# A change to a kernel

A Trainium2 kernel in raw Bass. Each change is traced through the code before it is run; then its result is given, and at the end why.

## The inputs

From the reference program:

~~~python
D_MODEL = 1024
BATCH = 1
SEQ = 256
DEPTH = 1
SC_WIDTH = D_MODEL
CONV_K = 3
GMLP_WIDTH = D_MODEL
GMLP_GROUPS = 8
GMLP_GROUP_DIM = GMLP_WIDTH // GMLP_GROUPS
CHUNK = 128
N_EXPERTS = 32
TOP_K = 4
D_FF = D_MODEL
SWIGLU_LIMIT = 7.0
SWIGLU_ALPHA = 1.702
MOE_BLOCK = 256
NORM_EPS = 1e-6
D_IN = 3 * SC_WIDTH + 2 * GMLP_WIDTH + 2 * D_MODEL
kernel_name = "hybrid_conv_gmlp_moe_adaln_trunk"
_drawn_inputs = setup_inputs
def setup_inputs(seed: int = 0) -> dict:
    key = jax.random.key(seed)
    ks = jax.random.split(key, 19)
    def nrm(k, shape, std):
        return jax.random.normal(k, shape, jnp.float32) * std
    return {
        "x": nrm(ks[0], (BATCH, SEQ, D_MODEL), 1.0),
        "c": nrm(ks[1], (BATCH, D_MODEL), 1.0),
        "w_ada": nrm(ks[2], (DEPTH, D_MODEL, 6 * D_MODEL), 0.5 * D_MODEL ** -0.5),
        "b_ada": nrm(ks[3], (DEPTH, 6 * D_MODEL), 0.1),
        "norm_mix_g": 1.0 + nrm(ks[4], (DEPTH, D_MODEL), 0.05),
        "w_in": nrm(ks[5], (DEPTH, D_MODEL, D_IN), D_MODEL ** -0.5),
        "conv_w": nrm(ks[6], (DEPTH, CONV_K, SC_WIDTH), CONV_K ** -0.5),
        "w_spatial": nrm(ks[7], (DEPTH, GMLP_GROUPS, CHUNK, CHUNK), CHUNK ** -0.5),
        "b_spatial": 1.0 + nrm(ks[8], (DEPTH, GMLP_GROUPS, CHUNK), 0.1),
        "ln_v_g": 1.0 + nrm(ks[9], (DEPTH, GMLP_WIDTH), 0.05),
        "w_out": nrm(ks[10], (DEPTH, D_MODEL, D_MODEL), D_MODEL ** -0.5),
        "norm_ffn_g": 1.0 + nrm(ks[11], (DEPTH, D_MODEL), 0.05),
        "router_w": nrm(ks[12], (DEPTH, D_MODEL, N_EXPERTS), D_MODEL ** -0.5),
        "router_b": nrm(ks[13], (DEPTH, N_EXPERTS), 0.01),
        "w_gate_up": nrm(ks[14], (DEPTH, N_EXPERTS, D_MODEL, 2 * D_FF), D_MODEL ** -0.5),
        "b_gate_up": nrm(ks[15], (DEPTH, N_EXPERTS, 2 * D_FF), 0.02),
        "w_down": nrm(ks[16], (DEPTH, N_EXPERTS, D_FF, D_MODEL), D_FF ** -0.5),
        "b_down": nrm(ks[17], (DEPTH, N_EXPERTS, D_MODEL), 0.02),
        "final_norm_g": 1.0 + nrm(ks[18], (D_MODEL,), 0.05),
    }
def setup_inputs(seed=0):
    import zlib
    import numpy as np
    out = dict(_drawn_inputs(seed))
    spreads = {}
    factors = {'b_spatial': 3.601, 'ln_v_g': 6.097, 'router_b': 11.754, 'b_gate_up': 8.0, 'b_down': 8.0}
    for name, (base, spread) in spreads.items():
        noise = np.random.default_rng([zlib.crc32(name.encode()), seed]).standard_normal(out[name].shape)
        drawn = base * np.exp(spread * noise) if base else spread * noise
        out[name] = __import__('jax').numpy.asarray(drawn.astype(out[name].dtype))
    for name, factor in factors.items():
        out[name] = (out[name] * factor).astype(out[name].dtype)
    return out
~~~

## The kernel

This version passes the check below. Parts that the changes do not touch are left out, as marked.

~~~python
import concourse.bass as bass
from concourse import mybir
from contextlib import ExitStack
def hybrid_trunk(nc, x_in, c_in, w_ada, b_ada, norm_mix_g, w_in, conv_w, w_spatial, b_spatial, ln_v_g,
                 w_out, norm_ffn_g, router_w, router_b, w_gate_up, b_gate_up, w_down, b_down,
                 final_norm_g, out):
    f32r = mybir.dt.float32r
    f32, i32, u32, bf16 = mybir.dt.float32, mybir.dt.int32, mybir.dt.uint32, mybir.dt.bfloat16
    ALU, ACT, AX = mybir.AluOpType, mybir.ActivationFunctionType, mybir.AxisListType
    ds = bass.ds
    P = 128
    DEPTH, D, D_IN = w_in.shape
    T = x_in.shape[1]
    E = router_w.shape[2]
    FF = w_down.shape[2]
    NG = w_spatial.shape[1]
    TOP_K = 4
    LIMIT, ALPHA, EPS = 7.0, 1.702, 1e-6
    TA = T // P
    KT = D // P
    HALF = 512
    NH = D // HALF
    CAP = 32
    MAXR = T // CAP
    NQ = P // CAP
    QC = D // NQ
# ... lines 27 to 29 left out
    QW = HALF // P
    assert DEPTH == 1 and T == 2 * P and D == 2 * HALF and FF == D and NG == KT and E == 32
    SC_X, SC_B, SC_C, U_, V_, GATE_A, GATE_B = range(7)
# ... lines 33 to 37 left out
    SPLITS = 2
# ... lines 39 to 45 left out
    split_units = [n for n, u in enumerate(units) if u[0] != "ada"]
# ... lines 47 to 50 left out
    with ctx:
        def sb(name, shape, dt=f32):
            return ctx.enter_context(nc.sbuf_tensor(name, shape, dt))
        def sem(name):
            return ctx.enter_context(nc.semaphore(name))
# ... lines 56 to 69 left out
        hT = sb("hT", [P, KT, T])
        mT = sb("mT", [P, KT, T])
        x_sb = sb("x_sb", [P, TA, D])
        HV = sb("HV", [P, TA, D])
        mod = sb("mod", [P, 3, HALF])
        EW = sb("EW", [P, 3 * HALF])
        b_gu = sb("b_gu", [P, HALF])
        ident = sb("ident", [P, P])
        iota = sb("iota", [P, CAP])
        pos = sb("pos", [P, TA, E])
        wts = sb("wts", [P, TA, E])
        cols = sb("cols", [P, 5 * KT])
        stat = sb("stat", [P, 64])
# ... lines 83 to 85 left out
        accA = tmp[:, 0:D].rearrange("p (t n) -> p t n", n=T)
        accB = tmp[:, D:2 * D].rearrange("p (t n) -> p t n", n=T)
        accC = tmp[:, 2 * D:3 * D].rearrange("p (t n) -> p t n", n=T)
        ws_nat = tmp[:, 0:D].rearrange("p (g s) -> p g s", g=NG)
        bs_all = tmp[:, 3 * D:4 * D].rearrange("p (g t) -> p g t", g=NG)
# ... lines 91 to 98 stand in the diff
        rb = late[:, 7 * P + E:7 * P + 2 * E]
        cT = late[:, 7 * P + 2 * E:7 * P + 2 * E + KT]
        shm = late[:, 7 * P + 2 * E + KT:7 * P + 2 * E + 2 * KT]
        scm = late[:, 7 * P + 2 * E + 2 * KT:7 * P + 2 * E + 3 * KT]
        sig = late[:, 8 * P:8 * P + HALF]
        stmp = late[:, 8 * P + HALF:8 * P + 2 * HALF]
        junk = [tmp[:, D:2 * D], tmp[:, 2 * D:3 * D]]
# ... lines 106 to 123 stand in the diff
            return slot(n, 2).rearrange("p (k n) -> p k n", k=KT)[:, rows_, :]
        PAIRS = SLOTS // 2
        GATE, UP, DOWN = range(3)
        TURN = PAIRS
# ... lines 128 to 134 left out
        S = work[:, 0:256].rearrange("p (a s) -> p a s", a=TA)
        Sw = work[:, 256:512].rearrange("p (a s) -> p a s", a=TA)
        SwT = work[:, 512:512 + T]
        hg = work[:, 768:768 + QC]
        hTg = work[:, 1024:1024 + QC].rearrange("p (q s) -> p q s", q=KQ)
        actT = work[:, 1280:1280 + QC].rearrange("p (q s) -> p q s", q=KQ)
        wts4 = work[:, 1280:1280 + TA * P].rearrange("p (a n) -> p a n", a=TA)
        sel = work[:, 1536:1536 + P].rearrange("p (j s) -> p j s", j=4)
        work2 = hT[:, :, :].rearrange("p k t -> p (k t)")
        yw = work2[:, 0:QC]
        yr = work2[:, QC:2 * QC]
        yp = work2[:, 2 * QC:2 * QC + PARTS * QC // 2].bitcast(bf16).rearrange("p (m n) -> p m n", m=PARTS)
        ST = work2[:, 4 * QC:4 * QC + T // 2].bitcast(bf16)
        gs, sg, ua = EW[:, 0:QC], EW[:, HALF:HALF + QC], EW[:, 2 * HALF:2 * HALF + QC]
        gfin = slot(block_slot(3 * (E - 2) + UP))[:, 0:D]
# ... lines 150 to 155 stand in the diff
        s_slot = [sem(f"s_slot{n}") for n in range(RING)]
        ada_used = sem("ada_used"); split_h = sem("split_h"); split_l = sem("split_l")
        c_ident = sem("c_ident"); c_iota = sem("c_iota"); c_late = sem("c_late"); pool_step = sem("pool_step")
        ws_masked = sem("ws_masked")
        dve_step = sem("dve_step")
        act_step = sem("act_step")
# ... lines 162 to 170 left out
        sec_act = sem("sec_act")
        sec_dve = sem("sec_dve")
        sp_done = sem("sp_done"); sp_used = sem("sp_used"); m_sum = sem("m_sum"); mh_ready = sem("mh_ready"); m_ready = sem("m_ready")
        hh_ready = sem("hh_ready"); hl_ready = sem("hl_ready")
# ... lines 175 to 181 stand in the diff
        wT_ready = sem("wT_ready"); table_ready = sem("table_ready"); y_zero = sem("y_zero"); pos_moved = sem("pos_moved"); over_ready = sem("over_ready")
        y_open = sem("y_open"); dn_zero = sem("dn_zero"); yw_ready = sem("yw_ready"); st_ready = sem("st_ready"); y_cut = sem("y_cut"); y_rest = sem("y_rest")
        s_block = [[sem(f"s_block{r}{q}") for q in range(4)] for r in range(PAIRS)]
        s_ready = sem("s_ready"); sw_ready = sem("sw_ready"); sel_ready = sem("sel_ready")
        gathered = sem("gathered"); hg_ready = sem("hg_ready"); hTg_done = sem("hTg_done")
# ... lines 187 to 196 left out
        out_v = w_out[0].rearrange("(k p) n -> p k n", p=P)
        gu_v = w_gate_up[0].rearrange("e (q k p) n -> e q p k n", k=2, p=P)
        dn_v = w_down[0].rearrange("e (q k p) n -> e q p k n", k=2, p=P)
        SS, VAR, STD, RST = 0, 4, 6, 8
# ... lines 201 to 206 stand in the diff
            return dve_order.index((h, s, b)) + 1
        act_order = [(h, s, b) for h in range(NH) for s in SECTIONS if s in (SC_C, GATE_A, U_, GATE_B) for b in range(2)]
        def act_bank(h, s, b):
            return act_order.index((h, s, b)) + 1
# ... lines 211 to 219 left out
        def part_of(t, c):
            k = KT // SPLITS
# ... lines 222 to 224 left out
        def _(sp):
            sp.dma_start(rows[4 * KT:5 * KT, :], c_in[0].rearrange("(k p) -> k p", p=P)).then_inc(s_rows, 16)
            sp.dma_start(rows[0:KT, :], norm_mix_g[0].rearrange("(k p) -> k p", p=P)).then_inc(s_rows, 16)
            sp.dma_start(rows[KT:4 * KT, :], conv_w[0].rearrange("j (k p) -> (j k) p", p=P)).then_inc(s_rows, 16)
            sp.dma_start(x_sb[:, :, :], x_in[0].rearrange("(a p) n -> p a n", p=P)).then_inc(s_x, 16)
            for n, (kind, s, h) in enumerate(units):
                if n >= RING:
                    m = n - RING
                    if m in ada_units:
                        sp.wait_ge(ada_used, ada_units.index(m) + 1)
                    else:
                        sp.wait_ge(split_l, SPLITS * (split_units.index(m) + 1))
# ... lines 237 to 243 left out
                if n == split_units[0]:
                    k = KT // SPLITS
                    sp.dma_start(dst[:, 0:k, :], src[:, 0:k, :]).then_inc(s_first, 16)
                    sp.dma_start(dst[:, k:KT, :], src[:, k:KT, :]).then_inc(s_slot[n % RING], 16)
                else:
                    sp.dma_start(dst, src).then_inc(s_slot[n % RING], 16)
                if n == split_units[1]:
                    sp.dma_start(ws_nat, w_spatial[0].rearrange("g t s -> t g s")).then_inc(s_ws, 16)
                    sp.dma_start(bs_all, b_spatial[0].partition_broadcast(P)).then_inc(s_bs, 16)
                    sp.dma_start(lng, ln_v_g[0].partition_broadcast(P)).then_inc(s_lng, 16)
                if n == split_units[3]:
                    for j in range(4):
                        sp.dma_start(mod[32 * j:32 * j + 32, 1:3, :], ba[j][1:3].partition_broadcast(32)).then_inc(s_bada_rest, 16)
                if n == split_units[5]:
                    gf = norm_ffn_g[0].rearrange("(j n) -> j n", j=NH)
                    for j in range(NH):
                        sp.dma_start(gffn[32 * j:32 * j + 32, :], gf[j].partition_broadcast(32)).then_inc(s_gffn, 16)
                    sp.dma_start(rw, router_w[0].rearrange("(k p) e -> p k e", p=P)).then_inc(s_rw, 16)
                    sp.dma_start(rb, router_b[0].partition_broadcast(P)).then_inc(s_rw, 16)
                    sp.dma_start(b_gu[:, :], b_gate_up[0].rearrange("e (j n) -> (e j) n", j=4)).then_inc(s_bgu, 16)
                    sp.wait_ge(cols_ready, 1)
                    sp.dma_start(b_dn[0:E, :], b_down[0]).then_inc(s_bdn, 16)
            def load(b, e, qs=range(4)):
                src = (gu_v[e, :, :, :, 0:FF], gu_v[e, :, :, :, FF:2 * FF], dn_v[e, :, :, :, :])[b % 3]
# ... lines 268 to 278 stand in the diff
            load(2, 0, (2, 3))
            load(3, 1, (0, 1))
            sp.wait_ge(mix_done, TA * NH)
            load(3, 1, (2, 3))
            load(4, 1)
            sp.wait_ge(table_ready, 1)
            load(1, 0, (3,))
            with sp.Fori(0, TURNS) as i:
                for b in range(PAIRS, PAIRS + 3 * TURN):
                    sp.wait_ge(released, 3 * TURN * i + b - PAIRS + 1)
                    load(b, TURN * i + b // 3)
            b = 3 * E - 1
            sp.wait_ge(released, b - PAIRS + 1)
            load(b, E - 1)
            sp.wait_ge(released, 3 * (E - 2) + UP + 1)
            sp.dma_start(gfin, final_norm_g[:].partition_broadcast(P)).then_inc(s_gfin, 16)
            for a in range(TA):
                sp.wait_ge(o_ready, NH * (a + 1))
                sp.dma_start(out[0, a * P:(a + 1) * P, :], x_sb[:, a, :]).then_inc(s_out, 16)
            sp.wait_ge(s_out, 16 * TA)
# ... lines 299 to 336 left out
        def _(act):
            A = nc.scalar.activation
            for j in range(4):
                act.dma_start(mod[32 * j:32 * j + 32, 0, :], ba[j][0].partition_broadcast(32)).then_inc(s_bada, 16)
            act.wait_ge(s_x, 16)
            for a in range(TA):
                A(junk[a], x_sb[:, a, :], ACT.Square, accum_out=stat[:, SS + a:SS + a + 1]).then_inc(x_sq, 1)
            act.wait_ge(x_var, 1)
            A(stat[:, STD:STD + TA], stat[:, VAR:VAR + TA], ACT.Sqrt).then_inc(x_std, 1)
            act.wait_ge(cols_ready, 1)
            A(cT, cols[:, 4 * KT:5 * KT], ACT.Silu).then_inc(silu_done, 1)
            def split_high(j, cs=range(SPLITS)):
                n = split_units[j]
                src = raw_slot(n).rearrange("p (k n) -> p k n", k=KT)
                for c in cs:
# ... lines 352 to 357 left out
                    A(part_of(wh[j % 2], c), part_of(src, c), ACT.Copy).then_inc(split_h, 1)
# ... lines 359 to 361 left out
            for k in range(KT // 2, KT):
                A(hf[:, k, :], B[k // 2][:, T * (k % 2):T * (k % 2) + T], ACT.Identity,
                  scale=scm[:, k:k + 1], bias=shm[:, k:k + 1]).then_inc(hT_act, 1)
            act.wait_ge(hT_dve, KT // 2)
            A(part_of(hh, 0), part_of(hf, 0), ACT.Copy).then_inc(hh_ready, 1)
            act.wait_ge(hT_act, KT // 2)
            A(part_of(hh, 1), part_of(hf, 1), ACT.Copy).then_inc(hh_ready, 1)
            split_high(0, (1,))
            split_high(1)
            for h in range(NH):
                split_high(2 + h)
                for a in range(TA):
                    act.wait_ge(v_done, NH * h + a + 1)
                    A(HV[:, a, h * HALF:(h + 1) * HALF], B[4 + 2 * h + a][:, :], ACT.Gelu,
                      accum_out=stat[:, VS + 2 * a + h:VS + 2 * a + h + 1]).then_inc(v_gelu, 1)
            act.wait_ge(v_mu, 1)
            for a in range(TA):
                A(junk[a], HV[:, a, :], ACT.Square, bias=stat[:, NMU + a:NMU + a + 1],
                  accum_out=stat[:, VSS + a:VSS + a + 1]).then_inc(v_sq, 1)
            act.wait_ge(v_var, 1)
            A(stat[:, VSTD:VSTD + TA], stat[:, VVAR:VVAR + TA], ACT.Sqrt).then_inc(v_std, 1)
            def m_high(h, b):
                act.wait_ge(m_sum, 2 * h + b + 1)
                A(mh[:, 4 * h + 2 * b:4 * h + 2 * b + 2, :], accB[:, 2 * b:2 * b + 2, :], ACT.Copy).then_inc(mh_ready, 1)
            for h in range(NH):
                for n, s in enumerate(SECTIONS):
                    for b in range(2):
# ... lines 389 to 397 left out
                        if s == SC_C:
# ... lines 399 to 402 left out
                            A(accA[:, 2 * b:2 * b + 2, :], bank.rearrange("p (t n) -> p t n", n=T), ACT.Copy).then_inc(sec_act, 1)
                        elif s == U_:
                            if h > 0:
                                act.wait_ge(m_sum, 2 * (h - 1) + b + 1)
                            A(accC[:, 2 * b:2 * b + 2, :], bank.rearrange("p (t n) -> p t n", n=T), ACT.Gelu).then_inc(sec_act, 1)
                        else:
# ... lines 409 to 412 left out
                            if s == GATE_B:
                                act.wait_ge(sec_dve, dve_bank(h, GATE_A, 1) if b == 0 else dve_bank(h, GATE_B, 0))
                            A(sig, bank, ACT.Sigmoid).then_inc(sec_act, 1)
                m_high(h, 1)
# ... lines 417 to 442 stand in the diff
                n = act.snap(rnd, min_val=0, max_val=ALL_ROUNDS)
                act.wait_ge(gmin_ready, n + 1)
                A(sg, gs, ACT.Sigmoid, scale=ALPHA).then_inc(sig_ready, 1)
                if not last:
                    act.wait_ge(gathered, n + 2)
                    A(hg, Db[:, 0:QC], ACT.Copy).then_inc(hg_ready, 1)
                act.wait_ge(actT_done, n + 1)
                A(actT, Xb[:, 0:QC].rearrange("p (q s) -> p q s", q=KQ), ACT.Copy).then_inc(actT_ready, 1)
                act.wait_ge(swT_done, n + 1)
                A(SwT, Ub[:, 0:T], ACT.Copy, accum_out=stat[:, WSL:WSL + 1]).then_inc(swT_ready, 1)
                act.wait_ge(down_done, n + 1)
                act.wait_ge(swT_ready, n + 2)
                A(yw, Db[:, 0:QC], ACT.Copy, scale=stat[:, WSL:WSL + 1]).then_inc(yw_ready, 1)
                act.reg_add(rnd, rnd, 1)
            def expert(e, last=False):
                more = act.value_load(rounds[0:1, ds(e, 1)], min_val=0, max_val=MAXR - 1)
# ... lines 459 to 462 left out
            act.wait_ge(table_ready, 1)
# ... lines 464 to 468 left out
            for h in range(NH):
                act.wait_ge(gf_done, h + 1)
                A(HV[:, 0, h * HALF:(h + 1) * HALF], B[4 + h][:, :], ACT.Copy).then_inc(gf_sb, 1)
            for n in range(TA * NH):
                act.wait_ge(x3_ready, n + 1)
                a, h = n // NH, n % NH
                A(EW[:, HALF * (n % 2):HALF * (n % 2) + HALF], x_sb[:, a, h * HALF:(h + 1) * HALF], ACT.Square,
                  accum_out=stat[:, SS3 + 2 * a + h:SS3 + 2 * a + h + 1]).then_inc(x3_sq, 1)
                act.wait_ge(x3_sq, n + 1)
                if n % NH == NH - 1:
                    act.wait_ge(x3_var, a + 1)
                    A(stat[:, STD3 + a:STD3 + a + 1], stat[:, VAR3 + a:VAR3 + a + 1], ACT.Sqrt).then_inc(x3_std, 1)
        @block.vector
        def _(dve):
            V = nc.vector
            steps = [0]
            def step(ins):
                steps[0] += 1
                ins.then_inc(dve_step, 1)
                dve.wait_ge(dve_step, steps[0])
            dve.wait_ge(x_sq, TA)
            V.tensor_scalar(stat[:, VAR:VAR + TA], stat[:, SS:SS + TA], 1.0 / D, EPS, ALU.mult, ALU.add).then_inc(x_var, 1)
            dve.wait_ge(x_std, 1)
            step(V.reciprocal(stat[:, RST:RST + TA], stat[:, STD:STD + TA]))
            for a in range(TA):
                V.tensor_scalar(HV[:, a, :], x_sb[:, a, :], stat[:, RST + a:RST + a + 1], None, ALU.mult).then_inc(xn_ready, 1)
# ... lines 495 to 497 left out
            V.tensor_copy(cond, cT.unsqueeze(2).broadcast_to([P, KT, 32])).then_inc(cond_ready, 1)
            def add_bias(i):
# ... lines 500 to 504 left out
                V.tensor_tensor(mod[:, i, :], B[7][:, :], mod[:, i, :], ALU.add).then_inc(mod_ready, 1)
# ... lines 506 to 510 left out
            V.scalar_tensor_tensor(scm.rearrange("p (j q) -> p j q", j=NH), mt[:, 2:4, :, 0], 1.0,
                                   cols[:, 0:KT].rearrange("p (j q) -> p j q", j=NH), ALU.add, ALU.mult).then_inc(scale_ready, 1)
# ... lines 513 to 534 left out
            V.tensor_scalar(stat[:, NMU:NMU + TA], stat[:, NMU:NMU + TA], -1.0 / D, None, ALU.mult).then_inc(v_mu, 1)
            dve.wait_ge(v_sq, TA)
            V.tensor_scalar(stat[:, VVAR:VVAR + TA], stat[:, VSS:VSS + TA], 1.0 / D, EPS, ALU.mult, ALU.add).then_inc(v_var, 1)
# ... lines 538 to 540 left out
            for a in range(TA):
                step(V.tensor_scalar(HV[:, a, :], HV[:, a, :], stat[:, NMU + a:NMU + a + 1],
                                     stat[:, VRST + a:VRST + a + 1], ALU.add, ALU.mult))
                V.tensor_tensor(HV[:, a, :], HV[:, a, :], lng, ALU.mult).then_inc(v_ready, 1)
# ... lines 545 to 551 left out
            for h in range(NH):
                for n, s in enumerate(SECTIONS):
                    for b in range(2):
# ... lines 555 to 561 left out
                        if s == SC_X:
# ... lines 563 to 566 left out
                            V.tensor_tensor(accA[:, two, :], accA[:, two, :], bank, ALU.mult).then_inc(sec_dve, 1)
# ... lines 568 to 574 left out
                        elif s == SC_B:
                            dve.wait_ge(sec_done, m + 1)
                            V.tensor_tensor(accB[:, two, :], accB[:, two, :], bank, ALU.mult).then_inc(sec_dve, 1)
                            dve.wait_ge(sec_dve, dve_bank(h, s, b))
                        elif s == GATE_A:
                            dve.wait_ge(sec_act, act_bank(h, s, b))
                            V.tensor_tensor(accB[:, two, :], accB[:, two, :], tiles(sig), ALU.mult).then_inc(sec_dve, 1)
                        elif s == U_:
                            c = 2 * h + b
                            dve.wait_ge(sp_done, c + 1)
                            bias = bs_all[:, 4 * h + 2 * b:4 * h + 2 * b + 2, :].unsqueeze(2).broadcast_to([P, 2, TA, P])
                            V.tensor_tensor(stmp.rearrange("p (t a n) -> p t a n", t=2, a=TA),
                                            B[6][:, :].rearrange("p (t a n) -> p t a n", t=2, a=TA), bias, ALU.add).then_inc(sp_used, 1)
                            dve.wait_ge(sp_used, c + 1)
                            dve.wait_ge(sec_act, act_bank(h, s, b))
                            step(V.tensor_tensor(accC[:, two, :], accC[:, two, :], tiles(stmp), ALU.mult))
                        elif s == GATE_B:
                            dve.wait_ge(sec_act, act_bank(h, s, b))
                            V.tensor_tensor(accC[:, two, :], accC[:, two, :], tiles(sig), ALU.mult).then_inc(sec_dve, 1)
                            dve.wait_ge(sec_dve, dve_bank(h, s, b))
                            V.tensor_tensor(accB[:, two, :], accB[:, two, :], accC[:, two, :], ALU.add).then_inc(m_sum, 1)
                    if s == U_:
# ... lines 597 to 637 stand in the diff
            for a in range(TA):
                step(V.max_index(topi[:, a, :], top[:, a, :], logits[:, a, :]))
            step(V.tensor_copy(topf, topi))
            oh = onehot.rearrange("p (a j) e -> p a j e", a=TA)
            for a in range(TA):
# ... lines 643 to 663 stand in the diff
                                    pos[:, a, ds(e, 1)], None, ALU.is_equal).then_inc(s_ready, 1)
            def select_weighted(e):
                for a in range(TA):
                    V.tensor_scalar(Sw[:, a, :].rearrange("p (g s) -> p g s", g=NQ), iota[:, :].unsqueeze(1).broadcast_to([P, NQ, CAP]),
                                    pos[:, a, ds(e, 1)], wts[:, a, ds(e, 1)], ALU.is_equal, ALU.mult).then_inc(sw_ready, 1)
            def select_bias(e):
                V.tensor_copy(sel, ident[:, ds(4 * e, 4)].unsqueeze(2).broadcast_to([P, 4, CAP])).then_inc(sel_ready, 1)
# ... lines 671 to 677 stand in the diff
            select_weighted(0)
            select_bias(0)
            dve.wait_ge(hTg_done, 1)
            V.tensor_copy(hTg, G[:, 0:QC].rearrange("p (q s) -> p q s", q=KQ)).then_inc(hTg_ready, 1)
            rnd = dve.alloc_register("dve_round")
            dve.reg_mov(rnd, 0)
            dve.wait_ge(table_ready, 1)
            def one_round(e, follower, last=False):
                n = dve.snap(rnd, min_val=0, max_val=ALL_ROUNDS)
                if not last:
                    dve.wait_ge(sw_ready, TA * n + TA)
                    V.tensor_scalar(pos[:, :, ds(e, 1)], pos[:, :, ds(e, 1)], -float(CAP), None, ALU.add).then_inc(pos_moved, 1)
                    dve.wait_ge(gathered, n + 1)
# ... lines 691 to 693 left out
                V.tensor_scalar(gs, G[:, 0:QC], LIMIT, None, ALU.min).then_inc(gmin_ready, 1)
                dve.wait_ge(sig_ready, n + 1)
                V.tensor_tensor(gs, gs, sg, ALU.mult).then_inc(gs_ready, 1)
                dve.wait_ge(up_done, n + 1)
                V.tensor_scalar(ua, Ub[:, 0:QC], LIMIT, -LIMIT, ALU.min, ALU.max).then_inc(clip_done, 1)
                dve.wait_ge(gs_ready, n + 1)
                dve.wait_ge(clip_done, n + 1)
                V.scalar_tensor_tensor(ua, ua, 1.0, gs, ALU.add, ALU.mult).then_inc(act_ready, 1)
                if not last:
                    dve.wait_ge(hTg_done, n + 2)
                    V.tensor_copy(hTg, G[:, 0:QC].rearrange("p (q s) -> p q s", q=KQ)).then_inc(hTg_ready, 1)
# ... lines 705 to 731 left out
            for a in range(TA):
                for g in range(NQ):
                    cs = slice(g * QC, (g + 1) * QC)
                    dve.wait_ge(gf_sb, NH if a else g * QC // HALF + 1)
                    step(V.tensor_tensor(HV[:, 1, cs], Yb[g][:, a * QC:(a + 1) * QC], HV[:, 0, cs], ALU.mult))
                    ins = V.tensor_tensor(x_sb[:, a, cs], x_sb[:, a, cs], HV[:, 1, cs], ALU.add)
# ... lines 738 to 742 left out
            for a in range(TA):
# ... lines 744 to 750 left out
                for h in range(NH):
                    cs = slice(h * HALF, (h + 1) * HALF)
# ... lines 753 to 755 left out
        def _(pe):
            M = nc.tensor.matmul
            TR = nc.tensor.transpose
            def arrived(n):
                pe.wait_ge(s_slot[n % RING], 16 * (n // RING + 1))
            def split_ready(j, k):
                if k % (KT // SPLITS) == 0:
                    pe.wait_ge(split_l, SPLITS * j + k // (KT // SPLITS) + 1)
# ... lines 764 to 769 left out
            TR(B[6][:, 0:5 * KT], rows, ident[0:5 * KT, 0:5 * KT]).then_inc(rowsT_done, 1)
# ... lines 771 to 797 left out
            for h in range(NH):
                if h == 0:
                    pe.wait_ge(scale_ready, 1)
                for c in range(SPLITS):
                    if h == 0:
                        pe.wait_ge(hl_ready, c + 1)
                    for a in range(TA):
# ... lines 805 to 808 left out
                        if c == SPLITS - 1:
                            t.then_inc(v_done, 1)
            pe.wait_ge(ws_masked, 1)
            for g in range(NG):
                t = TR(B[2 + g // 4][:, P * (g % 4):P * (g % 4) + P], ws_nat[:, g, :], ident[:, :])
            t.then_inc(wsT_done, 1)
            def spatial(c):
                if c == 0:
                    pe.wait_ge(v_ready, TA)
                    pe.wait_ge(v_gelu, TA * NH)
                else:
                    pe.wait_ge(sp_used, c)
                for g in (2 * c, 2 * c + 1):
                    for a in range(TA):
                        o = T * (g % 2) + P * a
                        t = M(B[6][:, o:o + P], HV[:, a, g * P:(g + 1) * P], wsT[:, g, :], start=True, stop=True)
                t.then_inc(sp_done, 1)
            for h in range(NH):
# ... lines 827 to 834 stand in the diff
                        if m >= 4 and m < 6:
                            pe.wait_ge(v_gelu, m - 3)
                        if m >= 6:
                            m0 = m - 6
# ... lines 839 to 843 left out
                        for tt in range(2):
                            for k in range(KT):
                                split_ready(j, k)
                                cs = slice(P * (2 * b + tt), P * (2 * b + tt) + P)
# ... lines 848 to 857 stand in the diff
            for h in range(NH):
                j = NH + NS * NH + h
                for ks in (range(0, KT - 2), range(KT - 2, KT)):
                    for a in range(TA):
                        for k in ks:
                            if h + a == 0 and k % 2 == 0:
                                pe.wait_ge(m_ready, k // 2 + 1)
                            split_ready(j, k)
                            ts = slice(a * P, (a + 1) * P)
                            t = product(B[TA * h + a][:, :], k, (mh[:, k, ts], ml[:, k, ts]), (wh[j % 2][:, k, :], wl[j % 2][:, k, :]))
                        if ks[-1] == KT - 1:
# ... lines 869 to 910 stand in the diff
                        t = M(Db[CAP * g:CAP * g + CAP, 0:QC], S[:, a, CAP * g:CAP * g + CAP], HV[:, a, g * QC:(g + 1) * QC],
                              start=(a == 0), stop=(a == TA - 1))
                t.then_inc(gathered, 1)
            def turn(dst, src, signal):
                for q in range(KQ):
                    t = TR(dst[:, P * q:P * q + P], src[:, P * q:P * q + P], ident[:, :])
                t.then_inc(signal, 1)
            def open_sum(g):
# ... lines 919 to 940 stand in the diff
            pe.reg_mov(rnd, 0)
            def stream(dst, src, b, uses, first):
                for k in range(KT):
                    if k % 2 == 0:
                        pe.wait_ge(s_block[b % PAIRS][k // 2], 16 * uses)
                    for g in range(NQ):
                        t = M(dst[CAP * g:CAP * g + CAP, 0:QC], src[:, k % KQ, CAP * (k // KQ):CAP * (k // KQ) + CAP],
                              w_half(block_slot(b), k)[:, g * QC:(g + 1) * QC], start=(first and k == 0), stop=(k == KT - 1))
                return t
            def bias(dst, j0):
                ts = [M(dst[CAP * g:CAP * g + CAP, 0:QC], sel[:, j0 + g // 2, :], b_gu[:, QC * (g % 2):QC * (g % 2) + QC],
                        start=True, stop=False) for g in range(NQ)]
                return ts[0]
            def scatter():
                for a in range(TA):
                    for m in range(PARTS):
                        for g in range(NQ):
                            rows_ = slice(CAP * g, CAP * g + CAP)
# ... lines 959 to 961 left out
            def one_round(e, b, turns, done, last=False):
# ... lines 963 to 967 left out
                stream(G, hTg, b + GATE, uses[GATE], False).then_inc(gate_done, 1)
# ... lines 969 to 973 left out
                if not last:
                    pe.wait_ge(yw_ready, n + 1)
                    pe.wait_ge(s_ready, TA * n + 2 * TA)
# ... lines 977 to 984 left out
                if not last:
                    pe.wait_ge(hg_ready, n + 2)
# ... lines 987 to 992 left out
                stream(Db, actT, b + DOWN, uses[DOWN], True).then_inc(down_done, 1)
# ... lines 994 to 1034 left out
~~~

## The check

Each version is built for the chip and then run in the instruction-level simulator with its race detector on. The run must end, and the outputs must be finite and agree with the reference within bounds. A version can fail by a data race, a semaphore race, a deadlock, NaN or inf, wrong values, a read of memory that it has not written, or a refusal by the build. The simulator fills memory that was never written with NaN and refuses most reads of bytes that still belong to an earlier tile.

## Change 1, to the kernel above

~~~diff
--- before.py
+++ after.py
@@ -91,8 +91,8 @@
         wsT = tmp[:, 4 * D:5 * D].rearrange("p (g t) -> p g t", g=NG)
         lng = tmp[:, 5 * D:6 * D]
         late = tmp[:, 6 * D:8 * D]
-        below = late[:, 0:P]
-        ones = late[:, P:2 * P]
+        below = late[:, 0:P // 2].bitcast(bf16)
+        ones = late[:, P:P + P // 2].bitcast(bf16)
         rw = late[:, 3 * P:3 * P + KT * E].rearrange("p (k e) -> p k e", k=KT)
         cond = late[:, 5 * P:5 * P + KT * 32].rearrange("p (k r) -> p k r", k=KT)
         stack = late[:, 7 * P:7 * P + E]
@@ -106,18 +106,21 @@
         hf = tmp[:, D:3 * D].rearrange("p (k t) -> p k t", t=T)
         rows = EW[0:5 * KT, HALF:HALF + P]
         gffn = EW[0:64, 2 * HALF:3 * HALF]
+        gffn_all = EW[:, 2 * HALF:3 * HALF]
+        gate = [sig, stmp]
         b_dn = EW[:, 0:2 * HALF]
         part = EW[:, 2 * HALF:2 * HALF + T]
         wT = EW[:, 2 * HALF + T:2 * HALF + 2 * T]
         onehot = mod[:, 0, 0:8 * E].rearrange("p (n e) -> p n e", e=E)
         logits = mod[:, 0, 8 * E:10 * E].rearrange("p (a e) -> p a e", a=TA)
-        mask = mod[:, 0, 10 * E:12 * E].rearrange("p (a e) -> p a e", a=TA)
+        mask = mod[:, 0, 10 * E:11 * E].bitcast(bf16).rearrange("p (a e) -> p a e", a=TA)
         top = mod[:, 0, 12 * E:12 * E + 16].rearrange("p (a j) -> p a j", a=TA)
         topi = mod[:, 0, 12 * E + 16:12 * E + 32].bitcast(u32).rearrange("p (a j) -> p a j", a=TA)
         topf = mod[:, 0, 12 * E + 32:12 * E + 48].rearrange("p (a j) -> p a j", a=TA)
         topw = mod[:, 0, 12 * E + 48:12 * E + 56].rearrange("p (a j) -> p a j", a=TA)
         negm = mod[:, 0, 12 * E + 56:12 * E + 58]
         esum = mod[:, 0, 12 * E + 58:12 * E + 60]
+        shl = mod[:, 0, 12 * E + 64:13 * E + 64]
         over = mod[0:1, 0, 0:E * (MAXR - 1)].rearrange("p (e m) -> p e m", e=E)
         nover = mod[0:1, 0, E * (MAXR - 1):E * MAXR]
         def w_half(n, rows_):
@@ -150,6 +153,7 @@
         B = [ctx.enter_context(nc.psum_tensor(f"B{n}", [P, HALF], f32)) for n in range(8)]
         Yb = B[0:NQ]
         G, Ub, Db, Xb = B[4], B[5], B[6], B[7]
+        ranks = B[7][:, T:T + 3 * E]
         s_x = sem("s_x"); s_rows = sem("s_rows"); s_bada = sem("s_bada"); s_bada_rest = sem("s_bada_rest"); s_first = sem("s_first"); s_gffn = sem("s_gffn")
         s_ws = sem("s_ws"); s_bs = sem("s_bs"); s_lng = sem("s_lng"); s_rw = sem("s_rw")
         s_bgu = sem("s_bgu"); s_bdn = sem("s_bdn"); s_gfin = sem("s_gfin"); s_out = sem("s_out")
@@ -175,7 +179,7 @@
         mix_done = sem("mix_done"); gm_done = sem("gm_done"); gm_sb = sem("gm_sb")
         x2_ready = sem("x2_ready"); xs_ready = sem("xs_ready"); x2_sq = sem("x2_sq"); x2_var = sem("x2_var"); x2_std = sem("x2_std")
         fs_row = sem("fs_row"); fs_done = sem("fs_done"); fh_done = sem("fh_done")
-        h2_ready = sem("h2_ready"); h2T_done = sem("h2T_done"); h2T_act = sem("h2T_act"); h2T_dve = sem("h2T_dve")
+        fhT_done = sem("fhT_done"); fhT_ready = sem("fhT_ready"); shl_done = sem("shl_done"); h2_ready = sem("h2_ready"); h2T_done = sem("h2T_done"); h2T_act = sem("h2T_act"); h2T_dve = sem("h2T_dve")
         part_done = sem("part_done"); part_ready = sem("part_ready"); lg_done = sem("lg_done")
         top_ready = sem("top_ready"); exp_done = sem("exp_done"); mask_ready = sem("mask_ready")
         wts_ready = sem("wts_ready"); rank_done = sem("rank_done"); wT_done = sem("wT_done")
@@ -201,6 +205,7 @@
         VS, NMU, VSS, VVAR, VSTD, VRST = 10, 14, 16, 18, 20, 22
         SS2, VAR2, STD2, RST2 = 24, 30, 32, 34
         SS3, VAR3, STD3, RST3 = 36, 42, 44, 46
+        WARM = 49
         WSL = 48
         dve_order = [(h, s, b) for h in range(NH) for s in SECTIONS if s not in (SC_C, U_) for b in range(2)]
         def dve_bank(h, s, b):
@@ -268,11 +273,14 @@
                 for q in qs:
                     sp.dma_start(w_half(block_slot(b), slice(2 * q, 2 * q + 2)), src[q]).then_inc(s_block[b % PAIRS][q], 16)
             assert [n % RING for n in (NU - 3, NU - 2, NU - 1)] == [1, 2, 0]
+            sp.wait_ge(split_l, SPLITS * (len(split_units) - 2))
+            load(0, 0, (2, 3))
+            sp.wait_ge(sp_done, NG // 2)
+            load(1, 0, (2,))
             sp.wait_ge(split_l, SPLITS * (len(split_units) - 1))
-            load(0, 0, (2, 3))
             load(2, 0, (0, 1))
             sp.wait_ge(m_ready, NH * 2)
-            load(1, 0, (0, 1, 2))
+            load(1, 0, (0, 1))
             sp.wait_ge(split_l, SPLITS * len(split_units))
             load(0, 0, (0, 1))
             sp.wait_ge(mix_done, TA)
@@ -417,26 +425,32 @@
             split_high(len(split_units) - 1)
             for h in range(NH):
                 act.wait_ge(gm_done, h + 1)
-                A(HV[:, 0, h * HALF:(h + 1) * HALF], B[4 + h][:, :], ACT.Copy).then_inc(gm_sb, 1)
+                A(gate[h], B[4 + h][:, :], ACT.Copy).then_inc(gm_sb, 1)
+            A(stat[:, WARM:WARM + 1], stat[:, VVAR:VVAR + 1], ACT.Sqrt).then_inc(act_step, 1)
             for n in range(TA * NH):
                 act.wait_ge(x2_ready, n + 1)
                 a, h = n % TA, n // TA
-                A(sig if n % 2 else stmp, x_sb[:, a, h * HALF:(h + 1) * HALF], ACT.Square,
+                A(gffn_all, x_sb[:, a, h * HALF:(h + 1) * HALF], ACT.Square,
                   accum_out=stat[:, SS2 + 2 * a + h:SS2 + 2 * a + h + 1]).then_inc(x2_sq, 1)
                 act.wait_ge(x2_sq, n + 1)
+                if n == TA - 1:
+                    act.wait_ge(h2T_done, 1)
+                    for b in (0, 1):
+                        A(hT[:, 2 * b:2 * b + 2, :], B[b][:, :].rearrange("p (k t) -> p k t", t=T), ACT.Copy).then_inc(h2T_act, 1)
             act.wait_ge(x2_var, 1)
             A(stat[:, STD2:STD2 + TA], stat[:, VAR2:VAR2 + TA], ACT.Sqrt).then_inc(x2_std, 1)
             act.wait_ge(h2T_done, 2)
-            for b in (2, 3):
-                A(hT[:, 2 * b:2 * b + 2, :], B[b][:, :].rearrange("p (k t) -> p k t", t=T), ACT.Copy).then_inc(h2T_act, 1)
+            A(hT[:, 6:8, :], B[3][:, :].rearrange("p (k t) -> p k t", t=T), ACT.Copy).then_inc(h2T_act, 1)
+            act.wait_ge(part_done, 1)
+            A(part, B[6][:, 0:T], ACT.Copy).then_inc(part_ready, 1)
             act.wait_ge(top_ready, 1)
             for a in range(TA):
                 A(topw[:, a, :], top[:, a, 0:TOP_K], ACT.Exp, bias=negm[:, a:a + 1],
                   accum_out=esum[:, a:a + 1]).then_inc(exp_done, 1)
+            act.wait_ge(gathered, 1)
+            A(hg, Db[:, 0:QC], ACT.Copy).then_inc(hg_ready, 1)
             act.wait_ge(wT_done, 1)
             A(wT, B[7][:, 0:T], ACT.Copy).then_inc(wT_ready, 1)
-            act.wait_ge(gathered, 1)
-            A(hg, Db[:, 0:QC], ACT.Copy).then_inc(hg_ready, 1)
             rnd = act.alloc_register("act_round")
             act.reg_mov(rnd, 0)
             def one_round(last=False):
@@ -597,41 +611,44 @@
                         add_bias(1 + h)
                 m_low(h, 1)
             split_low(len(split_units) - 1)
+            dve.wait_ge(fhT_done, 1)
+            st_ = B[6][:, :].rearrange("p (q j r) -> p j q r", q=QW, j=4)
+            V.tensor_copy(shm.rearrange("p (j q) -> p j q", j=NH), st_[:, 2:4, :, 0]).then_inc(fhT_ready, 1)
             dve.wait_ge(s_gffn, 16 * NH)
             dve.wait_ge(mod_ready, 3)
             V.scalar_tensor_tensor(mod[0:64, 2, :], mod[0:64, 2, :], 1.0, gffn, ALU.add, ALU.mult).then_inc(fs_row, 1)
+            dve.wait_ge(fs_row, 1)
             for n in range(TA * NH):
                 a, h = n % TA, n // TA
                 cs = slice(h * HALF, (h + 1) * HALF)
                 dve.wait_ge(mix_done, n + 1)
                 dve.wait_ge(gm_sb, h + 1)
-                step(V.tensor_tensor(HV[:, 1, cs], B[n][:, :], HV[:, 0, cs], ALU.mult))
-                V.tensor_tensor(x_sb[:, a, cs], x_sb[:, a, cs], HV[:, 1, cs], ALU.add).then_inc(x2_ready, 1)
+                step(V.tensor_tensor(HV[:, a, cs], B[n][:, :], gate[h], ALU.mult))
+                V.tensor_tensor(x_sb[:, a, cs], x_sb[:, a, cs], HV[:, a, cs], ALU.add).then_inc(x2_ready, 1)
                 dve.wait_ge(x2_ready, n + 1)
-                if a == TA - 1:
-                    dve.wait_ge(fs_done, h + 1)
-                    for a2 in range(TA):
-                        V.tensor_tensor(HV[:, a2, cs], x_sb[:, a2, cs], B[6 + h][:, :], ALU.mult).then_inc(xs_ready, 1)
+                dve.wait_ge(fs_done, h + 1)
+                V.tensor_tensor(HV[:, a, cs], x_sb[:, a, cs], B[6 + h][:, :], ALU.mult).then_inc(xs_ready, 1)
+                if n == TA - 1:
+                    dve.wait_ge(shl_done, 1)
+                    step(V.tensor_tensor(shl, B[6][:, T + TA * E:T + TA * E + E], rb, ALU.add))
             dve.wait_ge(x2_sq, TA * NH)
             step(V.tensor_tensor(stat[:, VAR2:VAR2 + TA], stat[:, SS2:SS2 + 4:2], stat[:, SS2 + 1:SS2 + 4:2], ALU.add))
             V.tensor_scalar(stat[:, VAR2:VAR2 + TA], stat[:, VAR2:VAR2 + TA], 1.0 / D, EPS, ALU.mult, ALU.add).then_inc(x2_var, 1)
+            dve.wait_ge(h2T_done, 2)
+            V.tensor_copy(hT[:, 4:6, :], B[2][:, :].rearrange("p (k t) -> p k t", t=T)).then_inc(h2T_dve, 1)
             dve.wait_ge(x2_std, 1)
             step(V.reciprocal(stat[:, RST2:RST2 + TA], stat[:, STD2:STD2 + TA]))
-            for h in range(NH):
+            def h_norm(h, a):
                 cs = slice(h * HALF, (h + 1) * HALF)
                 dve.wait_ge(fh_done, h + 1)
-                for a in range(TA):
-                    dve.wait_ge(xs_ready, TA * h + a + 1)
-                    V.scalar_tensor_tensor(HV[:, a, cs], HV[:, a, cs], stat[:, RST2 + a:RST2 + a + 1], B[4 + h][:, :], ALU.mult, ALU.add).then_inc(h2_ready, 1)
-            dve.wait_ge(h2T_done, 1)
-            for b in (0, 1):
-                V.tensor_copy(hT[:, 2 * b:2 * b + 2, :], B[b][:, :].rearrange("p (k t) -> p k t", t=T)).then_inc(h2T_dve, 1)
-            dve.wait_ge(part_done, 1)
-            V.tensor_copy(part, B[4][:, 0:T]).then_inc(part_ready, 1)
+                V.scalar_tensor_tensor(HV[:, a, cs], HV[:, a, cs], stat[:, RST2 + a:RST2 + a + 1], B[4 + h][:, :], ALU.mult, ALU.add).then_inc(h2_ready, 1)
+            h_norm(0, 0)
+            h_norm(0, 1)
+            h_norm(1, 0)
             dve.wait_ge(lg_done, 1)
-            dve.wait_ge(s_rw, 32)
-            step(V.tensor_tensor(logits, B[5][:, 0:TA * E].rearrange("p (a e) -> p a e", a=TA),
-                                 rb.unsqueeze(1).broadcast_to([P, TA, E]), ALU.add))
+            for a in range(TA):
+                step(V.scalar_tensor_tensor(logits[:, a, :], B[6][:, T + a * E:T + (a + 1) * E], stat[:, RST2 + a:RST2 + a + 1],
+                                            shl, ALU.mult, ALU.add))
             for a in range(TA):
                 step(V.max(top[:, a, :], logits[:, a, :]))
             V.tensor_scalar(negm, top[:, :, 0], -1.0, None, ALU.mult).then_inc(top_ready, 1)
@@ -643,21 +660,17 @@
                 step(V.tensor_tensor(oh[:, a], iota[:, 0:E].unsqueeze(1).broadcast_to([P, TOP_K, E]),
                                      topf[:, a, 0:TOP_K].unsqueeze(2).broadcast_to([P, TOP_K, E]), ALU.is_equal))
             for a in range(TA):
-                V.tensor_reduce(mask[:, a, :], oh[:, a].rearrange("p j e -> p e j"), AX.X, ALU.add).then_inc(mask_ready, 1)
+                V.tensor_reduce(mask[:, a, :], oh[:, a].rearrange("p j e -> p e j"), AX.X, ALU.max).then_inc(mask_ready, 1)
+            h_norm(1, 1)
             dve.wait_ge(exp_done, TA)
             dve.wait_ge(mask_ready, TA)
             step(V.reciprocal(esum, esum))
             step(V.tensor_tensor(topw, topw, esum.unsqueeze(2).broadcast_to([P, TA, TOP_K]), ALU.mult))
             for a in range(TA):
                 step(V.tensor_tensor(oh[:, a], oh[:, a], topw[:, a, :].unsqueeze(2).broadcast_to([P, TOP_K, E]), ALU.mult))
-            for a in range(TA):
-                V.tensor_reduce(wts[:, a, :], oh[:, a].rearrange("p j e -> p e j"), AX.X, ALU.add).then_inc(wts_ready, 1)
-            dve.wait_ge(wts_ready, TA)
-            V.tensor_copy(wts4.rearrange("p a (r e) -> p a r e", e=E), wts[:, :, :].unsqueeze(2).broadcast_to([P, TA, P // E, E])).then_inc(wts_ready, 1)
             dve.wait_ge(rank_done, 1)
-            step(V.scalar_tensor_tensor(pos[:, :, :], B[6][:, 0:TA * E].rearrange("p (a e) -> p a e", a=TA), 1.0, mask, ALU.add, ALU.mult))
+            step(V.scalar_tensor_tensor(pos[:, :, :], ranks[:, 0:TA * E].rearrange("p (a e) -> p a e", a=TA), 1.0, mask, ALU.add, ALU.mult))
             step(V.tensor_scalar(pos[:, :, :], pos[:, :, :], -1.0, None, ALU.add))
-            dve.wait_ge(wts_ready, TA)
             def select(e):
                 for a in range(TA):
                     V.tensor_scalar(S[:, a, :].rearrange("p (g s) -> p g s", g=NQ), iota[:, :].unsqueeze(1).broadcast_to([P, NQ, CAP]),
@@ -671,7 +684,11 @@
             dve.wait_ge(c_iota, 1)
             dve.wait_ge(c_ident, 1)
             select(0)
-            step(V.scalar_tensor_tensor(over, B[6][0:1, TA * E:TA * E + E].unsqueeze(2).broadcast_to([1, E, MAXR - 1]), 1.0 / CAP,
+            for a in range(TA):
+                V.tensor_reduce(wts[:, a, :], oh[:, a].rearrange("p j e -> p e j"), AX.X, ALU.add).then_inc(wts_ready, 1)
+            dve.wait_ge(wts_ready, TA)
+            V.tensor_copy(wts4.rearrange("p a (r e) -> p a r e", e=E), wts[:, :, :].unsqueeze(2).broadcast_to([P, TA, P // E, E])).then_inc(wts_ready, 1)
+            step(V.scalar_tensor_tensor(over, ranks[0:1, TA * E:TA * E + E].unsqueeze(2).broadcast_to([1, E, MAXR - 1]), 1.0 / CAP,
                                         iota[0:1, 1:MAXR].unsqueeze(1).broadcast_to([1, E, MAXR - 1]), ALU.mult, ALU.is_gt))
             step(V.tensor_reduce(nover, over, AX.X, ALU.add))
             V.tensor_copy(rounds[:, :], nover).then_inc(table_ready, 1)
@@ -827,8 +844,8 @@
                 for i, s in enumerate(SECTIONS):
                     j = NH + NS * h + i
                     for b in range(2):
-                        if s == U_:
-                            spatial(2 * h + b)
+                        if s == U_ and b == 0:
+                            spatial(2 * h)
                         m = 2 * (NS * h + i) + b
                         if m == 2:
                             pe.wait_ge(wsT_ready, 2)
@@ -848,10 +865,22 @@
                                 t = product(B[m % 6][:, T * tt:T * tt + T], k, (wh[j % 2][:, k, cs], wl[j % 2][:, k, cs]),
                                             (hh[:, k, :], hl[:, k, :]))
                         t.then_inc(sec_done, 1)
+                    if s == U_:
+                        spatial(2 * h + 1)
                     if i < 4:
                         modulation(1 + h, i)
             def spread(dst, i, j, signal):
                 M(dst[:, :], ident[:, 32 * j:32 * j + 1].broadcast_to([P, P]), mod[:, i, :], start=True, stop=True).then_inc(signal, 1)
+            def turn_x(a, ks):
+                for k in ks:
+                    c = T * (k % 2) + P * a
+                    t = TR(B[k // 2][:, c:c + P], HV[:, a, k * P:(k + 1) * P], ident[:, :])
+                return t
+            def route(ks):
+                for k in ks:
+                    j = k % 4
+                    t = M(B[6][32 * j:32 * j + 32, 0:T], rw[:, k, :], hT[:, k, :], start=(k < 4), stop=(k >= 4))
+                return t
             pe.wait_ge(c_late, 1)
             pe.wait_ge(mod_ready, 2)
             pe.wait_ge(sec_act, act_bank(NH - 1, GATE_A, 1))
@@ -869,42 +898,51 @@
                             t.then_inc(mix_done, 1)
                     if h == 0 and ks[0] == 0:
                         pe.wait_ge(sec_act, act_bank(NH - 1, GATE_B, 1))
-                        pe.wait_ge(sp_used, NG // 2)
                         for i in range(NH):
                             spread(B[4 + i], 1, i, gm_done)
+                        pe.wait_ge(sp_used, NG // 2)
+                        for q in range(QW):
+                            t = TR(B[6][:, P * q:P * q + P], mod[:, 1, P * q:P * q + P], ident[:, :])
+                        t.then_inc(fhT_done, 1)
+                    if h == NH - 1 and ks[0] == 0:
+                        pe.wait_ge(xs_ready, TA)
+                        for a in range(TA):
+                            t = turn_x(a, range(KT // 2))
+                        t.then_inc(h2T_done, 1)
+                        pe.wait_ge(s_rw, 32)
+                        for k in range(KT):
+                            t = M(B[6][:, T + TA * E:T + TA * E + E], shm[:, k:k + 1].broadcast_to([P, P]), rw[:, k, :],
+                                  start=(k == 0), stop=(k == KT - 1))
+                        t.then_inc(shl_done, 1)
                 if h == 0:
                     pe.wait_ge(fs_row, 1)
+                    pe.wait_ge(fhT_ready, 1)
                     for i in range(NH):
                         spread(B[6 + i], 2, i, fs_done)
                     pe.wait_ge(gm_sb, NH)
                     for i in range(NH):
                         spread(B[4 + i], 1, 2 + i, fh_done)
-            pe.wait_ge(x2_ready, TA * NH)
-            for k in range(KT):
-                pe.wait_ge(h2_ready, TA if k < KT // 2 else TA * NH)
-                for a in range(TA):
-                    c = T * (k % 2) + P * a
-                    t = TR(B[k // 2][:, c:c + P], HV[:, a, k * P:(k + 1) * P], ident[:, :])
-                if k % 4 == 3:
-                    t.then_inc(h2T_done, 1)
-            pe.wait_ge(s_rw, 32)
-            pe.wait_ge(h2T_dve, 2)
-            for k in range(KT):
-                if k == 4:
-                    pe.wait_ge(h2T_act, 2)
-                j = k % 4
-                t = M(B[4][32 * j:32 * j + 32, 0:T], rw[:, k, :], hT[:, k, :], start=(k < 4), stop=(k >= 4))
-            t.then_inc(part_done, 1)
+            pe.wait_ge(h2T_act, 2)
+            pe.wait_ge(shl_done, 1)
+            route(range(0, 4))
+            for a in range(TA):
+                pe.wait_ge(xs_ready, TA + a + 1)
+                t = turn_x(a, range(KT // 2, KT))
+            t.then_inc(h2T_done, 1)
+            pe.wait_ge(h2T_dve, 1)
+            route((4, 5))
+            pe.wait_ge(h2T_act, 3)
+            route((6, 7)).then_inc(part_done, 1)
             pe.wait_ge(part_ready, 1)
             for a in range(TA):
-                t = M(B[5][:, a * E:(a + 1) * E], part[:, a * P:(a + 1) * P], stack, start=True, stop=True)
+                t = M(B[6][:, T + a * E:T + (a + 1) * E], part[:, a * P:(a + 1) * P], stack, start=True, stop=True)
             t.then_inc(lg_done, 1)
             pe.wait_ge(mask_ready, TA)
-            M(B[6][:, 0:E], below, mask[:, 0, :], start=True, stop=True)
-            M(B[6][:, E:2 * E], below, mask[:, 1, :], start=True, stop=False)
-            M(B[6][:, E:2 * E], ones, mask[:, 0, :], start=False, stop=True)
-            M(B[6][:, 2 * E:3 * E], ones, mask[:, 0, :], start=True, stop=False)
-            M(B[6][:, 2 * E:3 * E], ones, mask[:, 1, :], start=False, stop=True).then_inc(rank_done, 1)
+            M(ranks[:, 0:E], below, mask[:, 0, :], start=True, stop=True)
+            M(ranks[:, E:2 * E], below, mask[:, 1, :], start=True, stop=False)
+            M(ranks[:, E:2 * E], ones, mask[:, 0, :], start=False, stop=True)
+            M(ranks[:, 2 * E:3 * E], ones, mask[:, 0, :], start=True, stop=False)
+            M(ranks[:, 2 * E:3 * E], ones, mask[:, 1, :], start=False, stop=True).then_inc(rank_done, 1)
             def gather():
                 for a in range(TA):
                     for g in range(NQ):
@@ -919,22 +957,21 @@
                 for a in range(TA):
                     M(Yb[g][:, a * QC:(a + 1) * QC], wT[:, a * P:(a + 1) * P], b_dn[:, g * QC:(g + 1) * QC],
                       start=(a == 0), stop=True, skip_group_check=True)
+            pe.wait_ge(s_ready, TA)
+            pe.wait_ge(h2_ready, TA * NH)
+            gather()
             pe.wait_ge(wts_ready, TA + 1)
             for a in range(TA):
                 t = TR(B[7][:, a * P:(a + 1) * P], wts4[:, a, :], ident[:, :])
             t.then_inc(wT_done, 1)
+            pe.wait_ge(hg_ready, 1)
+            turn(G, hg, hTg_done)
             pe.wait_ge(wT_ready, 1)
             pe.wait_ge(s_bdn, 16)
             pe.wait_ge(dn_zero, 1)
-            open_sum(0)
-            open_sum(1)
+            for g in range(NQ):
+                open_sum(g)
             pe.wait_ge(table_ready, 1)
-            pe.wait_ge(s_ready, TA)
-            gather()
-            open_sum(2)
-            pe.wait_ge(hg_ready, 1)
-            turn(G, hg, hTg_done)
-            open_sum(3)
             pe.wait_ge(y_zero, 2)
             pe.wait_ge(s_bgu, 16)
             rnd = pe.alloc_register("pe_round")
~~~

### Trace

1. The diff, hunk by hunk.
 - `below`, `ones`, `mask` become bf16 views.
 - New names: `gffn_all`, `gate = [sig, stmp]`, `shl` (`mod[:, 0]`, columns 448 to 479), `ranks = B[7][:, T:T + 3 * E]` (columns 256 to 351), `WARM = 49`, and semaphores `fhT_done`, `fhT_ready`, `shl_done`.
 - SP: expert 0's loads are issued earlier, on `split_l` and `sp_done`.
 - ACT: gate copies go to `gate[h]`, a warm-up Sqrt is added, hT copies are split, `part` moves to ACT, and `hg` precedes `wT`.
 - DVE: the FFN shift is transposed to `shm`, xs is made per tile, logits become `rst * raw + shl`, `h_norm` is spread out, and the wts work moves after `select(0)`.
 - PE: `spatial(2h+1)` moves, `turn_x` and `route` are added, B[6] carries route, logits and shl, B[7] carries ranks, and gather comes before the wT transposes.

2. Algebra. Is scaling after the router product valid? xs = x2·(1+scale)·g, so logits = rst·(xs·rw) + shift·rw + rb. `shl` supplies the last two terms. For the shift, B[6] column 128q+32j+r holds `mod[32j+r, 1, 128q+p]`. `st_[:, 2:4, :, 0]` is therefore chunks j=2,3, and `shm` index 4(j−2)+q is feature tile k. The values agree.

3. Dtypes. `mask` is 32 fp32 words, or 64 bf16, which is TA·E. The reduction is now `ALU.max` over 0/1 values and loses nothing. `below` and `ones` each give 128 bf16 columns, and both operands of each rank matmul are bf16. The writers of `below` and `ones` are in omitted Pool lines, under the same names. The `pos` instruction has one PSUM tensor and one SBUF tensor, which is legal.

4. Gate buffers. Can ACT overwrite `sig` or `stmp` while DVE reads them? `m_high(1, 1)` waits for `m_sum` 4, which DVE posts after the last GATE_B multiply and its `sec_dve` wait. Those reads are over.

5. `gffn_all`. The first Square follows `x2_ready` 1, and DVE passed `dve.wait_ge(fs_row, 1)` before that, so `gffn` is already consumed. Each Square is waited by `x2_sq`. `part` (EW 1024 to 1279) comes afterwards on ACT. The WARM Sqrt reads VVAR, covered by `v_var`, and writes column 49, which no printed name uses.

6. HV. For n=0 the product goes to `HV[:, 0, 0:512]` with a step wait, x2 is added and waited, then xs overwrites it. n=3 does the same for a=1, h=1. `h_norm` lost its `xs_ready` wait. Does anything order xs before it? PE waits `xs_ready` 3 and 4 before the second `turn_x`, posts `h2T_done` 2, and DVE waits for that. This also orders the transposes' reads of HV before the overwrite.

7. Deadlock. DVE at n=1 waits `shl_done`. PE needs `xs_ready` 2, which was issued just before that wait, and `s_rw`. `fs_done` needs `fs_row` and `fhT_ready`; `fhT_ready` needs `fhT_done`, which PE posts after `sp_used` 4. ACT needs `h2T_done` 1 after its second Square, and PE has that after `xs_ready` 2. `spatial(2h+1)` needs `sp_used` 2h+1, which DVE posts at b=0 from `sp_done` 2h+1. No cycle appears.

8. SP loads. `s_block[1][2]` gets its quarter after `sp_done` 4, when the spatial products that read `wsT` have completed. The exact slot addresses are in omitted lines. Quarter 3 still waits for `table_ready`. No address conflict can be shown from the printed lines.

9. B[6] after `shl_done`. DVE runs `V.tensor_tensor(shl, B[6][:, T + TA * E:...], rb, ALU.add)`, reading columns 320 to 351. PE next does the remaining mix products, then waits `h2T_act` 2 and `shl_done`, and runs `route(range(0, 4))` into `B[6][32j.., 0:T]`. Is the DVE read ordered before that write? `h2T_act` comes from ACT after `h2T_done` 1, with no dependence on the shl instruction. `shl_done` is PE's own signal. The first wait that covers the DVE read is `xs_ready` TA+1, and it stands after `route(range(0, 4))`. The columns are disjoint, but the bank and quadrants are the same and nothing orders the pair. The Trainium skill's PSUM page states that two engines in the same bank and quadrant collide even at different addresses, and that guarding must be by bank × quadrant.

10. The `ranks` bank. Before the change `over` read B[6] while the wT transposes wrote B[7]. Now `over` reads `ranks[0:1, 64:96]`, in B[7]. DVE's order is: `select(0)`, two wts reductions, the wts4 copy that makes `wts_ready` 3, then `over`. PE's order is: `s_ready` 2, `h2_ready` 4, gather, `pe.wait_ge(wts_ready, TA + 1)`, then `TR(B[7][:, a * P:(a + 1) * P], ...)`.

11. Does any PE wait cover `over`? `wts_ready` 3 is posted one instruction earlier. `pe.wait_ge(table_ready, 1)`, the wait that would cover it, now stands after the transposes and the open sums. So a PE write to B[7], partitions 0 to 127, and a DVE read of B[7], partition 0, are unordered. ACT's `A(wT, B[7][:, 0:T], ...)` is unordered with that read as well. If PE finishes gather early, the transposes and `over` start on the same signal; if gather is slow, `over` may be done by then. Timing alone separates them.

12. Other banks. Gather into B[6] follows `s_ready`, after DVE's logits reads. `turn` into B[4] follows `h2_ready` 4. The open sums on B[0] to B[3] follow the `h2T_dve` and `h2T_act` waits. Logits in B[6] follow `part_ready`. These are ordered.

13. The `onehot` reads by the late wts reductions come before `over` overwrites that region, and `wts_ready` TA is waited between them. That ordering holds.

14. Weighing. Values, dtypes and waits for data all hold. Two unordered same-bank pairs remain: shl read against route in B[6], met first in program order, and `over` read against the transposes in B[7]. The byte ranges are disjoint, so a detector that works only by address, or a timing that keeps the pairs apart, would let the version pass. With PSUM conflicts counted by bank, the forecast is a data race as a PSUM bank conflict, with B[7] the likelier to overlap in time.

Verdict before the run: it fails with a data race (chance of passing: 40 in 100).

### Result

The version failed with a data race.

~~~text
PsumBankConflict: PSUM bank conflict (core 0): PE WRITE(B6) and the earlier DVE READ(B6) both use PSUM bank 6, partitions 0-31, and nothing orders them: the earlier instruction is DVE instruction #124 and engine PE is only synchronized with DVE instructions through #123.
Prior Instruction I-1515 : DVE TensorTensor wait:S[shl_done]>=1 out=[dt.float32@mod_set+448:[[1536, 128], [1, 32]]] in=[dt.float32@B6_set+320:[[512, 128], [1, 32]], dt.float32@tmp_set+7072:[[8192, 128], [1, 32]]] op=AluOpType.add  update:S[dve_step]++1
Current Instruction I-4230 :  PE Matmult wait:S[shl_done]>=1 out=[dt.float32@B6_set:[[512, 32], [1, 256]]] in=[dt.float32@hT_set:[[2048, 128], [1, 256]], dt.float32@tmp_set+6528:[[8192, 128], [1, 32]]] start_tensor_calc=True stop_tensor_calc=False tile_size=(128, 32) tile_position=(0, 0) 
~~~

## Trying a fix

Step 9 found this: DVE #124 is the `shl` add reading B6 at 320; I-4230 is route's first write. Step 11's B7 pair needs `table_ready` earlier. Also, `turn_x(0, ...)` overwrites B[3] after `xs_ready` 3, before DVE's n=3 read; k=6, 7 need `xs_ready` 4.

~~~diff
--- before.py
+++ after.py
@@ -925,8 +925,10 @@
             pe.wait_ge(h2T_act, 2)
             pe.wait_ge(shl_done, 1)
+            pe.wait_ge(xs_ready, TA + 1)
             route(range(0, 4))
-            for a in range(TA):
-                pe.wait_ge(xs_ready, TA + a + 1)
-                t = turn_x(a, range(KT // 2, KT))
+            turn_x(0, (4, 5))
+            pe.wait_ge(xs_ready, TA * NH)
+            turn_x(0, (6, 7))
+            t = turn_x(1, range(KT // 2, KT))
             t.then_inc(h2T_done, 1)
             pe.wait_ge(h2T_dve, 1)
@@ -962,4 +964,5 @@
             gather()
             pe.wait_ge(wts_ready, TA + 1)
+            pe.wait_ge(table_ready, 1)
             for a in range(TA):
                 t = TR(B[7][:, a * P:(a + 1) * P], wts4[:, a, :], ident[:, :])
@@ -972,5 +975,4 @@
             for g in range(NQ):
                 open_sum(g)
-            pe.wait_ge(table_ready, 1)
             pe.wait_ge(y_zero, 2)
             pe.wait_ge(s_bgu, 16)
~~~

`xs_ready` 3 follows DVE's step wait on `shl`, and `xs_ready` 4 follows its read of B[3]. Both need only `mix_done`, gates and spreads already issued by PE, so no cycle arises. `table_ready` follows the `over` read and needs nothing from the transposes. No semaphore or space is added. The remaining risk is an address conflict of the earlier SP loads, or the extra `act_step` increment, in left-out lines. Chance of passing: 83 in 100.

The patched version passed the check.

The run confirms that the three waits, as moved, satisfy the check together; none was moved alone in a run, nor was the patched version run on a chip. The patch cures the fault but orders more than needed: `route(range(0, 4))` now waits for DVE's n=2 work, losing that overlap. The forecast's "need only `mix_done`, gates and spreads already issued by PE" is false: ACT copies the gates, and `xs_ready` 3 also needs `shl_done`. The named risks were guesses at left-out lines.

## Why change 1 failed

The deciding rule is in the Trainium skill's PSUM page: guard by bank and quadrant, since a TensorE write and a VectorE read there collide even at disjoint columns. Before the change `route`'s products went to B[4] and there was no `shl`; for B[3], `pe.wait_ge(x2_ready, TA * NH)` stood before every transpose. A chip would be harmed whenever the two overlap in time (error status, wrong data read); how often they would is not run.

The trace in hindsight. Step 9 decided it, and it holds.

Step 11 is false in "the transposes and `over` start on the same signal": `over` has no wait after the wts4 copy; its last one is `wts_ready` TA (2), while the transposes wait for 3. Its missing order stands in the code, but that B[7] pair was never reported by itself, since the run stopped at B[6]. The patched version orders it with `table_ready` before the transposes.

Step 14 doubted whether disjoint columns or timing could hide the pair; the message settles that the checker works by bank and by order. "B[7] the likelier" was a guess. Steps 3 and 8 rested partly on left-out lines.

Step 14 is also false in "Two unordered same-bank pairs remain", and its disjoint byte ranges do not hold for a further pair, in B[3], which the trace missed and the try's cause names. For the same reason "waits for data all hold" is false: the transposes of k=6 and 7 could overwrite the mix product in B[3] before DVE read it. No run reported that pair by itself either; the patched version passed with it ordered.

To carry over. When a change packs a new result into unused columns of a PSUM bank, check that the next write by another engine to the same bank and quadrants waits for a signal that is ordered after the read of that result. The writer's own completion signal to the reader does not order that read before the next write.
